# A change to a kernel

A Trainium2 kernel in raw Bass. Each change is traced through the code before it is run; then its result is given, and at the end why.

## The inputs

From the reference program:

~~~python
D_MODEL = 1024
BATCH = 1
SEQ = 1024
DEPTH = 1
D_MIX = D_MODEL
N_BRANCH = 3
LRU_HEADS = 4
LRU_BLOCK = D_MIX // LRU_HEADS
LRU_CONV_WIDTH = 4
LRU_C = 8.0
HGRN_HEADS = 8
HGRN_DK = D_MIX // HGRN_HEADS
HGRN_DV = D_MIX // HGRN_HEADS
HGRN_CHUNK = 64
GATE_CLIP = 30.0
CONF_WIDTH = 31
MEM_LEN = 256
XA_HEADS = 4
XA_HEAD_DIM = D_MODEL // XA_HEADS
D_FF = 4 * D_MODEL
EPS = 1e-6
IN_SPLIT_SIZES = (D_MIX, D_MIX,
                  D_MIX, D_MIX, D_MIX, D_MIX,
                  D_MIX, D_MIX,
                  N_BRANCH * D_MODEL)
N_IN = sum(IN_SPLIT_SIZES)
kernel_name = "hybrid_rglru_hgrn2_conformer_block"
~~~

The reference program's inputs, by name, type and shape:

~~~text
x: float32 [1, 1024, 1024]
mem: float32 [1, 256, 1024]
hgrn_lower_bounds: float32 [1, 1024]
norm_pre_mix: float32 [1, 1024]
norm_post_mix: float32 [1, 1024]
w_in: float32 [1, 1024, 11264]
lru_conv_w: float32 [1, 4, 1024]
lru_conv_b: float32 [1, 1024]
lru_wx: float32 [1, 4, 256, 256]
lru_bx: float32 [1, 1024]
lru_wa: float32 [1, 4, 256, 256]
lru_ba: float32 [1, 1024]
lru_lambda: float32 [1, 1024]
hgrn_norm_g: float32 [1, 128]
conf_dw_w: float32 [1, 31, 1024]
conf_dw_b: float32 [1, 1024]
conf_ln_g: float32 [1, 1024]
conf_ln_b: float32 [1, 1024]
w_branch: float32 [1, 3, 1024, 1024]
w_mix_out: float32 [1, 1024, 1024]
norm_pre_xa: float32 [1, 1024]
norm_post_xa: float32 [1, 1024]
mem_norm_g: float32 [1, 1024]
xa_wq: float32 [1, 1024, 1024]
xa_wkv: float32 [1, 1024, 2048]
xa_wo: float32 [1, 1024, 1024]
norm_pre_mlp: float32 [1, 1024]
norm_post_mlp: float32 [1, 1024]
mlp_w1: float32 [1, 1024, 4096]
mlp_w2: float32 [1, 4096, 1024]
~~~

## The kernel

This version passes the check below. Parts that the changes do not touch are left out, as marked.

~~~python
from contextlib import ExitStack
import concourse.bass as bass
from concourse import mybir
F32 = mybir.dt.float32
F32R = mybir.dt.float32r
U8 = mybir.dt.uint8
ACT = mybir.ActivationFunctionType
ALU = mybir.AluOpType
AX_X = mybir.AxisListType.X
P = 128
D = 1024
T = 1024
M = 256
KB = D // P
# ... lines 15 to 26 left out
XA_SCALE = float(D // XA_HEADS) ** -0.5
# ... lines 28 to 40 left out
N_GATE = N_HG + 4 * KB
N_BR = N_GATE + 3 * KB
N_MIX = N_BR + 2 * 3 * KB
# ... lines 44 to 47 left out
W_BR = N_BR
# ... lines 49 to 53 left out
BR_ORDER = ((0, 0), (1, 0), (0, 1), (1, 1), (2, 0), (2, 1))
# ... lines 55 to 60 left out
    def at(self, ins):
        ins.then_inc(self.sem, 1)
        self.k += 1
        return self.base + self.k
# ... lines 65 to 67 left out
        self.per, self.start, self.before = per, start, self.base + self.k
    def body(self, i):
        self.base, self.k = self.before + (i - self.start) * self.per, 0
    def end(self, n):
        assert self.k == self.per, (self.k, self.per)
        self.base, self.k = self.before + (n - self.start) * self.per, 0
def runs(eng, n, peel=1):
    yield from range(peel)
    with eng.Fori(peel, n) as i:
        yield i
def first(i):
    return type(i) is int and i == 0
def build(nc, xT, memT, wall, lru_gates, params, masks, ident_in, out):
    with ExitStack() as ctx:
        def sem(name):
            return ctx.enter_context(nc.semaphore(name))
        def sems(name, n=2):
            return [sem(f"{name}{i}") for i in range(n)]
        origin = -(-nc.sbuf_base // 64) * 64
        def at(name, offset, shape, dt=F32):
            return nc.alloc_sbuf_tensor_at(name, shape, dt, offset=origin + offset)
        ROW = T * 4
        HROW = HALF * 4
        ident = at("ident", 0, [P, P])
        ones = at("ones", 512, [P, P])
        par = at("par", 1472, [P, KB, NP])
        der = at("der", 1472 + 4 * KB * NP, [P, 16, KB])
        small = at("small", 1472 + 4 * KB * NP + 512, [P, 16])
        WGT = 1472 + 4 * KB * NP + 512 + 64
        w_raw = at("w_raw", WGT, [P, 2, KB, P])
        w_hi = at("w_hi", WGT + 2 * ROW, [P, 2, KB, P], F32R)
        w_lo = at("w_lo", WGT + 4 * ROW, [P, 2, KB, P], F32R)
        w_kv = at("w_kv", WGT + 2 * ROW, [P, 4, KB, P])
        KV_SLOT = (0, 2, 1, 3)
        M0 = N_CONF // 2
        HT = WGT + 6 * ROW
        h_hi = at("h_hi", HT, [P, KB, T], F32R)
        h_lo = at("h_lo", HT + KB * ROW, [P, KB, T], F32R)
        xsq = at("xsq", HT + 14 * ROW, [P, 2, T])
        CONV = HT + 16 * ROW
        PAD = CW - 1
        UB = (T + PAD + 2) * 4
        ub = [at(f"ub{p}", CONV + p * UB, [P, T + PAD]) for p in range(2)]
        sigb = at("sigb", CONV + 2 * UB, [P, T])
        cout = at("cout", CONV + 2 * UB + 3 * ROW, [P, T])
        gbuf = at("gbuf", CONV + 2 * UB + 4 * ROW, [P, T])
        lvmask = at("lvmask", CONV + 2 * UB + 3 * ROW, [P, LEVELS, HALF], U8)
        cmu = at("cmu", CONV + 2 * UB + 5 * ROW, [P, T])
        crs = at("crs", CONV + 2 * UB + 6 * ROW, [P, T])
        ARENA = CONV + 2 * UB + 7 * ROW
        kv_sb = [at(f"kv{i}", CONV + 2 * i * ROW, s, F32R) for i, s in
                 enumerate(([P, KB, M], [P, KB, M], [P, MT, D], [P, MT, D]))]
        macc = [at(f"macc{h}", CONV + h * 4 * ROW, [P, KB, HALF]) for h in range(2)]
        gst = [at(f"gst{i}", ARENA + (18 + i) * ROW, [P, 2, HALF]) for i in range(2)]
        cdev = at("cdev", HT + 8 * ROW, [P, KB, T])
        assert 5 * ROW <= 2 * UB + 3 * ROW
        xx = [at(f"xx{h}", CONV + h * 4 * ROW, [P, KB, HALF]) for h in range(2)]
        sqm = at("sqm", ARENA - ROW, [P, 2, HALF])
        x_sb = at("x_sb", ARENA, [P, KB, T])
        mem = at("mem", ARENA + 8 * ROW, [P, KB, M])
        mem_g = at("mem_g", ARENA + 10 * ROW, [P, KB, M])
        k_t = at("k_t", ARENA + 12 * ROW, [P, 2, M])
        m_rt = at("m_rt", ARENA + 12 * ROW + 2 * M * 4, [P, MT])
        m_id = at("m_id", ARENA + 13 * ROW, [P, MT, P])
        mem_sq = at("mem_sq", ARENA + 14 * ROW, [P, KB, M])
        x_acc = at("x_acc", ARENA + 16 * ROW, [P, T])
        x_r = at("x_r", ARENA + 17 * ROW, [P, T])
        m_acc = at("m_acc", ARENA + 18 * ROW, [P, M])
        m_r = at("m_r", ARENA + 18 * ROW + 1024, [P, M])
        ht = at("ht", ARENA + 14 * ROW, [P, 2, T])
        LXB = (T + 2 * LW) * 4
        lxb = [at(f"lxb{p}", ARENA + p * LXB, [P, T + LW - 1]) for p in range(2)]
        L = ARENA + 2 * LXB
        lxc = at("lxc", L, [P, 2, T])
        lxc_hi = at("lxc_hi", L + 2 * ROW, [P, 2, T], F32R)
        lxc_lo = at("lxc_lo", L + 4 * ROW, [P, 2, T], F32R)
        ltanh = at("ltanh", L + 2 * ROW, [P, 2, T])
        ldec = at("ldec", L + 4 * ROW, [P, 2, T])
        lg_raw = at("lg_raw", L + 6 * ROW, [P, 2, 2, 2 * P])
        lg_hi = at("lg_hi", L + 7 * ROW, [P, 2, 2, 2 * P], F32R)
        lg_lo = at("lg_lo", L + 8 * ROW, [P, 2, 2, 2 * P], F32R)
        lgx = at("lgx", L + 9 * ROW, [P, 2, T])
        lga = at("lga", L + 11 * ROW, [P, 2, T])
        lsq = at("lsq", L + 13 * ROW, [P, 2, T])
        lgel = at("lgel", L + 15 * ROW, [P, 2, T])
        TOP = L + 17 * ROW
        assert origin + TOP <= nc.sbuf_usable_end, (origin + TOP, nc.sbuf_usable_end)
        names = ("zc", "sp", "sn", "f", "b", "k", "q", "qp2", "kp", "kp2", "vt", "vtok", "gg", "attn",
                 "kr", "krt", "qpf", "state", "osq")
        hg = {}
        for i, name in enumerate(names):
            hg[name] = at(f"hg_{name}", ARENA + i * ROW, [P, T])
        hqp = [at(f"hg_qp{i}", ARENA + (7, 19)[i // 2] * ROW + i % 2 * HROW, [P, HALF]) for i in range(4)]
        hkp = [at(f"hg_kp{i}", ARENA + (8 + i // 2) * ROW + i % 2 * HROW, [P, HALF]) for i in range(3)]
        hg["qs"] = at("hg_qs", CONV, [P, T])
        hg["nw"] = at("hg_nw", CONV + 2 * UB + 6 * ROW, [P, T])
        assert ROW <= UB
        hg["oc"] = at("hg_oc", CONV + 2 * UB + ROW, [P, T])
        hg["rt"] = at("hg_rt", CONV + 2 * UB + 2 * ROW, [P, T])
        yb_hi = [at(f"yb_hi{s}", ARENA + s * 8 * ROW, [P, KB, HALF], F32R) for s in range(2)]
        yb_lo = [at(f"yb_lo{s}", ARENA + s * 8 * ROW + 4 * ROW, [P, KB, HALF], F32R) for s in range(2)]
        yst = [at(f"yst{i}", ARENA + (16 + i) * ROW, [P, 2, HALF]) for i in range(2)]
        nt = [at(f"nt{i}", ARENA + (17 - i) * ROW, [P, 2, HALF]) for i in range(2)]
        xs_mix = at("xs_mix", ARENA + 8 * ROW, [P, 4, 2, HALF])
        xs_xa = at("xs_xa", HT + 12 * ROW, [P, 4, 2, HALF])
        xs_end = at("xs_end", HT, [P, 4, 2, HALF])
        xs_of = (xs_mix, xs_mix, xs_xa, xs_xa, xs_xa, xs_end)
        nacc = [at(f"nacc{h}", ARENA + 18 * ROW + h * HROW, [P, HALF]) for h in range(2)]
        rn = [at(f"rn{h}", ARENA + 19 * ROW + h * HROW, [P, HALF]) for h in range(2)]
        assert origin + ARENA + 20 * ROW <= nc.sbuf_usable_end, (origin + ARENA + 20 * ROW, nc.sbuf_usable_end)
        hx_hi = [at(f"hx_hi{h}", HT + h * 8 * ROW, [P, KB, HALF], F32R) for h in range(2)]
        hx_lo = [at(f"hx_lo{h}", HT + h * 8 * ROW + 4 * ROW, [P, KB, HALF], F32R) for h in range(2)]
        kh, kl = (at(f"k_{s}", HT + 2 * i * ROW, [P, KB, M], F32R) for i, s in enumerate(("hi", "lo")))
        vh, vl = (at(f"v_{s}", HT + (4 + 2 * i) * ROW, [P, MT, D], F32R) for i, s in enumerate(("hi", "lo")))
# ... lines 182 to 185 left out
        xa = ctx.enter_context(nc.psum_tensor("xa", [P, T], F32))
        xb = ctx.enter_context(nc.psum_tensor("xb", [P, T], F32))
        cacc = [xa, xb]
# ... lines 189 to 195 left out
        stat = [xa[:, h * HALF:(h + 1) * HALF] for h in range(2)]
# ... lines 197 to 202 left out
        conv_d = dram("conv_d", [KB, P, T])
# ... lines 204 to 206 left out
        x_d = dram("x_d", [D, T])
        branch_d = (lru_d, hgrn_d, conv_d)
        def half_pair(d, t, h):
            return d[bass.ds(t, 2), :, h * HALF:(h + 1) * HALF].rearrange("t p n -> p t n")
# ... lines 211 to 224 left out
        mm_done = sem("mm_done")
        evac = sems("evac")
        dve_step, act_step = sem("dve_step"), sem("act_step")
# ... lines 228 to 234 left out
        conv_done, conv_stored, glu_stored, glu_loaded = sem("conv_done"), sem("conv_stored"), sem("glu_stored"), sems("glu_loaded")
# ... lines 236 to 245 left out
        gate_stored = sems("gate_stored")
        csum_ready, cmean_mm, cmean_ready, cdev_ready, cdev_sq, cvar_ready, cvar_mm, cstd_ready = (
            sem(s) for s in ("csum_ready", "cmean_mm", "cmean_ready", "cdev_ready", "cdev_sq",
                             "cvar_ready", "cvar_mm", "cstd_ready"))
        cdev_loaded, y_loaded = sems("cdev_loaded", KB // 2), sems("y_loaded")
# ... lines 251 to 271 left out
        def _(pe):
# ... lines 273 to 295 left out
            def half_pair(m, r, hi, lo, between=None):
                for u in range(2):
                    if u and between:
                        between()
                    pe.wait_ge(w_split, 2 * (m - M0) + u + 1)
                    pe.wait_ge(evac[u], max(m - 1, N_BR // 2) if type(m) is int else m - 1)
                    product(u, half_bank(u, r), hi, lo).then_inc(mm_done, 1)
            def half_tiles(m0, hi, lo):
                with pe.Fori(m0 // 2, m0 // 2 + 2) as i:
                    for r in range(2):
                        half_pair(2 * i + r, r, hi, lo)
# ... lines 307 to 330 left out
            nc.tensor.matmul(xa[:, 0:M], ones[:], m_acc[:], start=True, stop=True).then_inc(mem_stat, 1)
# ... lines 332 to 351 left out
            with pe.Fori(0, KB // 2) as b:
# ... lines 353 to 359 left out
                for p in range(2):
                    for g, acc in enumerate((xa, xb)):
# ... lines 362 to 389 left out
            def keys_turn(h):
                pe.wait_ge(kr_ready, h)
                pe.wait_ge(vtok_done, h)
                in_order(NCH - 1, lambda slot, ch: nc.tensor.transpose(xa[:, slot], hg["kr"][:, ch], ident[:])).then_inc(ktr_done, 1)
            def chunk_states(h):
                pe.wait_ge(krt_done, h)
                in_order(NCH - 1, lambda slot, ch: nc.tensor.matmul(
                    xa[:, slot], hg["krt"][:, slot], hg["vtok"][:, ch], start=True, stop=True)).then_inc(ds_done, 1)
# ... lines 398 to 407 left out
            def head_stat(h):
                pe.wait_ge(osq_done, h)
                for n in range(2):
                    cols = slice(n * HALF, (n + 1) * HALF)
                    mm = nc.tensor.matmul(xa[:, cols], ones[:], hg["osq"][:, cols], start=True, stop=True)
# ... lines 413 to 424 left out
                half_of(1, 0)
                head_output(h)
                half_of(1, 1).then_inc(mm_done, 1)
                head_stat(h)
            for h in runs(pe, KB):
                m = N_HG // 2 + 2 * h
                if first(h):
                    full_tile(m, 0)
                    full_tile(m, 1)
                else:
                    tiles_beside_tail(m, h)
                take(m + 1, 0)
                half_of(0, 0)
                if first(h):
                    half_of(0, 1).then_inc(mm_done, 1)
                pe.wait_ge(evac[1], m + 1)
                if not first(h):
                    pe.wait_ge(oc_done, h)
                per_chunk(NCH, lambda c, ch: nc.tensor.matmul(
                    xb[:, ch], hg["k"][:, ch], hg["q"][:, ch], start=True, stop=True)).then_inc(diag_done, 1)
                if first(h):
                    take(m + 1, 1)
                    quarter_of(1, 0, 0)
                    level(h, 1)
                else:
                    half_of(0, 1).then_inc(mm_done, 1)
                    level(h, 1)
                    take(m + 1, 1)
                    quarter_of(1, 0, 0)
                level(h, 2)
                quarter_of(1, 0, 1)
                level(h, 3)
                quarter_of(1, 1, 0)
                level(h, 4)
                quarter_of(1, 1, 1).then_inc(mm_done, 1)
                level(h, 5)
                pe.wait_ge(evac[0], m + 2)
                if not first(h):
                    pe.wait_ge(hy_ready, h)
                per_chunk(NCH, lambda c, ch: nc.tensor.transpose(xa[:, ch], hg["vt"][:, ch], ident[:])).then_inc(vtr_done, 1)
            tiles_beside_tail(N_GATE // 2, KB)
            with pe.Fori(N_GATE // 2 + 1, N_BR // 2) as m:
                full_tile(m, 0)
                full_tile(m, 1)
            def all_tokens_sum(acc, ready, count, done):
                pe.wait_ge(ready, count)
                for n in range(2):
                    cols = slice(n * HALF, (n + 1) * HALF)
                    mm = nc.tensor.matmul(xa[:, cols], ones[:], acc[:, cols], start=True, stop=True)
# ... lines 474 to 487 stand in the diff
                pe.wait_ge(nacc_ready[h], q)
                nc.tensor.matmul(stat[h], ones[:], nacc[h][:], start=True, stop=True).then_inc(nstat_done[h], 1)
            def pre_stat(c):
                h, q = c % 2, 2 * (c // 2) + 2
                pe.wait_ge(nacc_ready[h], q)
                nc.tensor.matmul(stat[h], ones[:], nacc[h][:], start=True, stop=True).then_inc(nstat_done[h], 1)
            def half_stage(n0, hi, lo, c=None):
                m = n0 // 2
                half_pair(m, 0, hi, lo, (lambda: post_stat(c)) if c is not None else None)
                for j in range(1, 4):
                    half_pair(m + j, j % 2, hi, lo)
                if c is not None and c < 4:
                    pre_stat(c)
            pe.wait_ge(mg_split, 8)
            half_stage(N_MIX, hx_hi[0], hx_lo[0])
            pe.wait_ge(mg_split, 16)
            half_stage(N_MIX + KB, hx_hi[1], hx_lo[1], 0)
            pe.wait_ge(hx_split, 4)
            half_stage(N_Q, hx_hi[0], hx_lo[0], 1)
            pe.wait_ge(hx_split, 8)
            def scores(i):
                h, hd = divmod(i, XA_HEADS)
                for st in range(ST):
                    c = i * ST + st
                    if c >= ST:
                        pe.wait_ge(exp_done, c - ST + 1)
                    rows = slice(st * P, (st + 1) * P)
                    for k in range(2):
                        t = 2 * hd + k
                        mm = mm3(score_bank(st), yb_hi[h][:, t, rows], yb_lo[h][:, t, rows], kh[:, t], kl[:, t], k == 0, k == 1)
                    mm.then_inc(sc_done, 1)
            def probs_turn(i):
                pe.wait_ge(p_ready, ST * (i + 1))
                for mt in range(MT):
                    for st in range(ST):
                        at0 = mt * HALF + st * P
                        mm = nc.tensor.transpose(xa[:, at0:at0 + P], prob[i % 2][:, st, mt * P:(mt + 1) * P], ident[:])
                mm.then_inc(tr_done, 1)
            def values(i):
                pe.wait_ge(pt_split, i + 1)
                if i == 0:
                    pe.wait_ge(v_loaded, 32)
                    for u in range(2):
                        pe.wait_ge(evac[u], N_WO // 2)
                elif i < 2 * XA_HEADS - 1:
                    pe.wait_ge(o_split, 2 * i)
                for dt in range(2):
                    t = 2 * (i % XA_HEADS) + dt
                    for mt in range(MT):
# ... lines 537 to 547 left out
            for j in range(3):
                half_pair((N_Q + KB) // 2 + j, j % 2, hx_hi[1], hx_lo[1])
            half_pair(N_WO // 2 - 1, 1, hx_hi[1], hx_lo[1], first_scores)
# ... lines 551 to 558 left out
            half_pair(N_WO // 2, 0, yb_hi[0], yb_lo[0], last_but_one)
            values(7)
            pe.wait_ge(o_split, 14)
            for j in range(1, 4):
                half_pair(N_WO // 2 + j, j % 2, yb_hi[0], yb_lo[0])
            pe.wait_ge(o_split, 16)
            half_stage(N_WO + KB, yb_hi[1], yb_lo[1], 2)
            for h in range(2):
                n0 = N_MLP + h * 2 * FFB * KB
                pe.wait_ge(hx_split, 8 + 4 * (h + 1))
                for kind, b in MLP_ORDER:
                    if kind == "up" and b == 0:
                        half_stage(n0, yb_hi[h], yb_lo[h], 3 + h)
                    elif kind == "up":
                        half_tiles(n0 // 2, yb_hi[h], yb_lo[h])
# ... lines 574 to 579 left out
        def _(dve):
            v = nc.vector
            s = Steps(dve, dve_step)
            def done(ins):
                s.wait(s.at(ins))
# ... lines 585 to 588 left out
            def newton(y, t, total, scale):
                done(v.scalar_tensor_tensor(t, total, EPS / scale, t, ALU.add, ALU.mult))
                return v.scalar_tensor_tensor(y, t, 1.5, y, ALU.subtract, ALU.mult)
# ... lines 592 to 616 left out
            done(newton(m_r[:], m_acc[:], xa[:, 0:M], 1.0 / D))
# ... lines 618 to 675 left out
            done(newton(x_r[:], x_acc[:], xb[:], 1.0 / D))
# ... lines 677 to 691 left out
            def conv_taps(src, c, taps, base):
                for j in taps:
                    w = pc(c, CONF_W + j)
                    acc = cacc[j % 2][:]
                    if j == CW - 1:
                        s.wait(base + j - 1)
                        ins = v.scalar_tensor_tensor(cout[:], src[:, j:j + T], w, acc, ALU.mult, ALU.add)
# ... lines 699 to 707 left out
            def cout_free(q, stored):
                if stored:
                    dve.wait_ge(conv_stored, 16 * q)
            def conv_end(q, stored, last, even=cout, odd=cacc[1]):
                s.wait(last)
                add(cout[:], even[:], odd[:]).then_inc(conv_done, 1)
# ... lines 714 to 716 left out
                add(cmu[:], cmu[:], cout[:]).then_inc(csum_ready, 1)
# ... lines 718 to 816 left out
            def states(h):
                dve.wait_ge(ylru_stored, 16 * KB // 2)
                dve.wait_ge(ds_done, h)
                done(v.tensor_copy(hg["state"][:, 0:CHUNK], xa[:, 0:CHUNK]))
                for c in range(1, NCH - 1):
                    ch = slice(c * CHUNK, (c + 1) * CHUNK)
                    end = TIME_ORDER[c] * CHUNK + (CHUNK - 1 if c < NCH // 2 else 0)
                    ins = v.scalar_tensor_tensor(hg["state"][:, ch], hg["state"][:, (c - 1) * CHUNK:c * CHUNK],
                                                 f[:, end:end + 1], xa[:, ch], ALU.mult, ALU.add)
# ... lines 826 to 832 left out
            def normed_output(h, gated):
                dve.wait_ge(hrt_done, h)
                done(newton(hg["rt"][:], hg["nw"][:], xa[:], 1.0 / P))
# ... lines 836 to 892 left out
            with dve.Fori(1, KB) as h:
                s.body(h)
                head(h)
            s.end(KB)
            scores_out(KB - 1, LEVELS)
            states(KB)
            normed_output(KB, gated_output(KB, N_GATE // 2))
            dve.wait_ge(glu_loaded[0], 16)
            cout_free(KB // 2 - 1, True)
            last = conv_taps(ub[1], KB - 2, range(CW), s.base + s.k)
            conv_end(KB // 2 - 1, True, last)
            def centred(p):
                idx, j = divmod(p, 4)
                h = BR_ORDER[idx][1]
                cols = slice(h * HALF, (h + 1) * HALF)
                dve.wait_ge(cdev_ready, KB)
                dve.wait_ge(y_split, p - 1)
                for u in range(2):
                    mul(yst[p % 2][:, u], cdev[:, 2 * j + u, cols], crs[:, cols]).then_inc(y_pre, 1)
            def split_branch(p):
                idx, j = divmod(p, 4)
                dve.wait_ge(y_hi_done, p + 1)
                low(yb_lo[idx % 2][:, 2 * j:2 * j + 2], yst[p % 2][:], yb_hi[idx % 2][:, 2 * j:2 * j + 2]).then_inc(y_split, 1)
            v.memset(ub[0][:, 0:PAD], 0.0)
            done(v.memset(crs[:], 0.0))
            for i in range(KB // 2):
                dve.wait_ge(glu_loaded[1 - i % 2], 16 * ((i + 1) // 2) + 16)
                cout_free(i + KB // 2, True)
                base = s.base + s.k
                if i < KB // 2 - 1:
                    last = conv_taps(ub[i % 2], 2 * i + 1, range(CW), base)
                else:
                    conv_taps(ub[i % 2], 2 * i + 1, range(9), base)
                    split_branch(i - 1)
                    conv_taps(ub[i % 2], 2 * i + 1, range(9, 25), base)
                    split_branch(i)
                    last = conv_taps(ub[i % 2], 2 * i + 1, range(25, CW), base)
                conv_end(i + KB // 2, True, last)
                if 0 < i < KB // 2 - 1:
                    split_branch(i - 1)
            def mixed_low(q):
                h, j = BR_ORDER[q // 4][1], q % 4
                for u in range(2):
                    t = 2 * j + u
                    dve.wait_ge(mg_hi_done, KB * h + t + 1)
                    low(hx_lo[h][:, t], macc[h][:, t], hx_hi[h][:, t]).then_inc(mg_split, 1)
            def deviations(j):
                dve.wait_ge(cdev_loaded[j], 16)
                for u in range(2):
                    t = 2 * j + u
                    sub(cdev[:, t], cmu[:], cdev[:, t]).then_inc(cdev_ready, 1)
            def variance(j):
                for u, buf in enumerate((cout, gbuf)):
                    dve.wait_ge(cdev_sq, 2 * j + u + 1)
                    if j or u:
                        dve.wait_ge(cvar_ready, 2 * j + u)
                    add(crs[:], crs[:], buf[:]).then_inc(cvar_ready, 1)
            for q in range(24):
                idx, j = divmod(q, 4)
                br, h = BR_ORDER[idx]
                m = N_BR // 2 + q
                slot = gst[q % 2]
                if q < 20:
                    if BR_ORDER[idx + 1][0] == 2:
                        centred(q + 4)
                    split_branch(q + 4)
                dve.wait_ge(g_loaded[q % 2], 16 * (q // 2) + 16)
                for u in range(2):
                    dve.wait_ge(mm_done, 2 * m + u + 1)
                    out_ = slot[:, u] if br else macc[h][:, 2 * j + u]
                    mul(out_, half_bank(u, q % 2), slot[:, u]).then_inc(evac[u], 1)
                if br:
                    if br == 2:
                        dve.wait_ge(g_used, sums_to(4 * BR_ORDER.index((1, h)) + j))
                    for u in range(2):
# ... lines 968 to 982 stand in the diff
            def post_sums(c, j):
                h = c % 2
                for u in range(2):
                    t = 2 * j + u
                    if t == 0:
                        continue
                    dve.wait_ge(sq_done, KB * c + t + 1)
                    if t > 1:
                        dve.wait_ge(sum_used, 6 * c + t - 1)
                    if t < KB - 1:
                        add(sums[h], sums[h], sqm[:, u]).then_inc(sum_used, 1)
                    else:
                        add(nacc[h][:], sums[h], sqm[:, u]).then_inc(nacc_ready[h], 1)
            def root(c, q):
                h = c % 2
                dve.wait_ge(nrt_done[h], q)
                done(newton(rn[h][:], nacc[h][:], stat[h], 1.0 / D))
            def residual(c, j):
                h = c % 2
                pair = xx[h][:, 2 * j:2 * j + 2]
                if c < 4:
                    if j == 0:
                        for u in range(2):
                            dve.wait_ge(evac[u], (N_MIX, N_MIX + KB, N_WO, N_WO + KB)[c] // 2 + 4)
                    both = rn[h][:].rearrange("p (o n) -> p o n", o=1).to_broadcast([P, 2, HALF])
                    last = s.at(mul(pair, pair, both))
                else:
                    for u in range(2):
                        t = 2 * j + u
                        last = s.at(scaled(xx[h][:, t], xx[h][:, t], par[:, t, G_POST_MLP:G_POST_MLP + 1], rn[h][:]))
                s.wait(last)
                dve.wait_ge(xs_loaded[j], 16 * (c + 1))
                sub(pair, xs_of[c][:, j], pair).then_inc(x_new, 1)
            def pre_low(c, j):
                h, gain = c % 2, (G_PRE_XA, G_PRE_MLP)[c // 2]
                hi, lo = ((hx_hi, hx_lo), (yb_hi, yb_lo))[c // 2]
                for u in range(2):
                    t = 2 * j + u
                    dve.wait_ge(hn_hi_done, KB * c + t + 1)
                    ins = v.scalar_tensor_tensor(lo[h][:, t], xx[h][:, t], par[:, t, gain:gain + 1], hi[h][:, t].bitcast(F32),
                                                 ALU.mult, ALU.subtract)
                ins.then_inc(hx_split, 1)
            def pre_sums(c, j):
                h = c % 2
                sq = nt[j % 2]
                dve.wait_ge(xnsq_done, 4 * c + j + 1)
                if j == 0:
                    ins = add(sums[h], sq[:, 0], sq[:, 1])
                else:
                    dve.wait_ge(xn_used, 3 * c + j)
                    done(add(sums[h], sums[h], sq[:, 0]))
# ... lines 1034 to 1058 left out
            def query_out(h, t):
                dve.wait_ge(q_hi_done, KB * h + t + 1)
                low(yb_lo[h][:, t], half_bank(t % 2, t // 2 % 2), yb_hi[h][:, t]).then_inc(evac[t % 2], 1)
# ... lines 1062 to 1099 left out
            def value_low(i, dt):
                h, hd = divmod(i, XA_HEADS)
                dve.wait_ge(o_hi_done, 2 * i + dt + 1)
                low(yb_lo[h][:, 2 * hd + dt], value_bank(i, dt), yb_hi[h][:, 2 * hd + dt]).then_inc(o_split, 1)
# ... lines 1104 to 1106 left out
            for i in range(2 * XA_HEADS):
# ... lines 1108 to 1111 left out
                low(pt_lo[:], xa[:].rearrange("p (m n) -> p m n", m=MT), pt_hi[:]).then_inc(pt_split, 1)
# ... lines 1113 to 1192 left out
        def _(act):
            a = nc.scalar
            s = Steps(act, act_step)
            def done(ins):
                s.wait(s.at(ins))
            def copy(out, x, scale=1.0):
                return a.activation(out, x, ACT.Copy, scale=scale)
            def rsqrt(y, t, x, scale):
                done(a.activation(y, x, ACT.Abs_reciprocal_sqrt, bias=eps, scale=scale))
                return a.activation(t, y, ACT.Square, scale=(scale / 2) ** 0.5)
# ... lines 1203 to 1206 left out
            rsqrt(m_r[:], m_acc[:], xa[:, 0:M], 1.0 / D).then_inc(mem_rt, 1)
# ... lines 1208 to 1224 left out
            rsqrt(x_r[:], x_acc[:], xb[:], 1.0 / D).then_inc(x_rt, 1)
# ... lines 1226 to 1245 left out
            for b in runs(act, KB // 2):
# ... lines 1247 to 1259 left out
                for p in range(2):
                    for g, (out_, acc, bias) in enumerate(((lgx, xa, LRU_BX), (lga, xb, LRU_BA))):
# ... lines 1262 to 1273 left out
            def state_keys(h):
                act.wait_ge(ktr_done, h)
                last = (NCH - 1) * CHUNK
                copy(hg["krt"][:, 0:last], xa[:, 0:last]).then_inc(krt_done, 1)
# ... lines 1278 to 1286 left out
            def output_norm(h):
                act.wait_ge(hstat_done, h)
                rsqrt(hg["rt"][:], hg["nw"][:], xa[:], 1.0 / P).then_inc(hrt_done, 1)
            def head(h):
# ... lines 1291 to 1305 left out
                ins.then_inc(evac[0], 1)
                act.wait_ge(lv_ready, LEVELS * h + 1)
                act.wait_ge(mm_done, 2 * m + 4)
                a.activation(hg["sp"][:], ps[1][:], ACT.Sigmoid).then_inc(hsigg, 1)
                act.wait_ge(vtr_done, h + 1)
                copy(hg["vtok"][:], xa[:]).then_inc(vtok_done, 1)
            act.wait_ge(glu_stored, 16 * (KB // 2 + 1))
            head(0)
            s.loop(1, start=1)
            with act.Fori(1, KB) as h:
                s.body(h)
                head(h)
            s.end(KB)
            state_keys(KB)
            def branch_high(p):
                idx, j = divmod(p, 4)
                y = yst[p % 2]
                if BR_ORDER[idx][0] == 2:
                    for u in range(2):
                        act.wait_ge(y_pre, KB * BR_ORDER[idx][1] + 2 * j + u + 1)
                        c = 2 * j + u
                        last = s.at(a.activation(y[:, u], y[:, u], ACT.Silu, bias=pc(c, CONF_LB), scale=pc(c, CONF_G)))
                    s.wait(last)
                else:
                    act.wait_ge(y_loaded[p % 2], 16 * (p // 2 + 1))
                copy(yb_hi[idx % 2][:, 2 * j:2 * j + 2], y[:]).then_inc(y_hi_done, 1)
            for i in range(4):
                for r in range(3):
                    for u, buf in enumerate((sigb, gbuf)):
                        m = N_GATE // 2 + 3 * i + r
                        if r or not first(i):
                            act.wait_ge(gate_stored[u], 48 * i + 16 * r)
                        act.wait_ge(mm_done, 2 * m + u + 1)
                        a.activation(buf[:], ps[u][:], ACT.Sigmoid).then_inc(evac[u], 1)
                        if first(i) and r == 0:
                            (output, output_norm)[u](KB)
                    if r == 1:
                        branch_high(i)
            def mixed_high(q):
                h, j = BR_ORDER[q // 4][1], q % 4
                for u in range(2):
                    t = 2 * j + u
                    act.wait_ge(g_used, sums_to(q - 1) + u + 1)
                    copy(hx_hi[h][:, t], macc[h][:, t]).then_inc(mg_hi_done, 1)
            for q in range(24):
                idx, j = divmod(q, 4)
                if idx and j == 0:
                    act.wait_ge(mm_done, N_BR + KB * idx)
                if q < 20:
                    branch_high(q + 4)
# ... lines 1356 to 1364 stand in the diff
                        else:
                            act.wait_ge(cvar_ready, t - 1)
# ... lines 1367 to 1373 stand in the diff
            def post_evict(c, j):
                h, gain = c % 2, (G_POST_MIX, G_POST_XA)[c // 2]
                m = (N_MIX, N_MIX + KB, N_WO, N_WO + KB)[c] // 2 + j
                if j == 0 and c < 2:
                    act.wait_ge(mg_split, KB * (c + 1))
                elif j == 0:
                    act.wait_ge(hx_split, 4 * (c - 1))
                    act.wait_ge(nacc_ready[h], 2)
                    act.wait_ge(x_stored, 16 * 8)
                for u in range(2):
                    t = 2 * j + u
                    act.wait_ge(mm_done, 2 * m + u + 1)
                    if t > 2:
                        act.wait_ge(sum_used, 6 * c + t - 2)
                    elif t and c:
                        act.wait_ge(nacc_ready[1 - h], 2 * ((c - 1) // 2) + 1)
                    a.activation(sqm[:, u] if t else sums[h], half_bank(u, j % 2), ACT.Square).then_inc(sq_done, 1)
                    a.activation(xx[h][:, t], half_bank(u, j % 2), ACT.Identity, scale=par[:, t, gain:gain + 1]).then_inc(evac[u], 1)
            def norm_root(c, q):
                h = c % 2
                act.wait_ge(nstat_done[h], q)
                rsqrt(rn[h][:], nacc[h][:], stat[h], 1.0 / D).then_inc(nrt_done[h], 1)
            def load_residual(c, j):
                act.dma_start(xs_of[c][:, j], rows_pair(xT if c < 2 else x_d, j, c % 2)).then_inc(xs_loaded[j], 16)
            def new_x(c, j):
                h = c % 2
                act.wait_ge(x_new, 4 * c + j + 1)
                pair = xx[h][:, 2 * j:2 * j + 2]
                if c >= 4:
                    act.dma_start(rows_pair(out, j, h), pair).then_inc(out_stored, 16)
                    return
                act.dma_start(rows_pair(x_d, j, h), pair).then_inc(x_stored, 16)
                if c % 2 == 0:
                    load_residual(c + 1, j)
                gain, hi = (G_PRE_XA, G_PRE_MLP)[c // 2], (hx_hi, yb_hi)[c // 2][h]
                for u in range(2):
                    t = 2 * j + u
                    a.activation(hi[:, t], xx[h][:, t], ACT.Identity, scale=par[:, t, gain:gain + 1]).then_inc(hn_hi_done, 1)
                if j > 1:
                    act.wait_ge(xn_used, 3 * c + j - 1)
                elif c:
                    act.wait_ge(nacc_ready[1 - h], 2 * ((c - 1) // 2) + 2)
                a.activation(nt[j % 2][:], pair, ACT.Square).then_inc(xnsq_done, 1)
            def chain(c, pair):
                q = 2 * (c // 2) + 1
                norm_root(c, q)
                pair(0)
                new_x(c, 0)
                new_x(c, 1)
                if c % 2:
                    pair(1)
                new_x(c, 2)
# ... lines 1426 to 1441 left out
            def query_high(h, t):
                act.wait_ge(mm_done, N_Q + KB * h + t + 1)
                copy(yb_hi[h][:, t], half_bank(t % 2, t // 2 % 2)).then_inc(q_hi_done, 1)
# ... lines 1445 to 1474 left out
            for i in range(2 * XA_HEADS):
# ... lines 1476 to 1479 left out
                copy(pt_hi[:], xa[:].rearrange("p (m n) -> p m n", m=MT)).then_inc(pt_hi_done, 1)
                if i + 2 < 2 * XA_HEADS:
                    exponentials(i + 2)
                for dt in range(2):
                    act.wait_ge(pv_done, 2 * i + dt + 1)
                    copy(yb_hi[h][:, 2 * hd + dt], value_bank(i, dt)).then_inc(o_hi_done, 1)
# ... lines 1486 to 1542 left out
        def _(sp):
            def weights(m, u, shift=0):
                if type(m) is not int or m > M0:
                    sp.wait_ge(w_split, 2 * (m - M0) + u - 1)
                sp.dma_start(w_raw[:, u], wall[bass.ds(2 * m + u - shift, 1)].rearrange("o p n -> p (o n)")).then_inc(w_loaded[u], 16)
            def weight_tiles(n0, n1, shift=0):
                with sp.Fori(n0 // 2, n1 // 2) as m:
                    for u in range(2):
                        weights(m, u, shift)
            def weights_of(m, q):
                weights(m + q // 2, q % 2)
# ... lines 1554 to 1572 left out
            def conf_store(i):
# ... lines 1574 to 1576 left out
                sp.dma_start(one(conv_d, 2 * i - 2), cout[:]).then_inc(conv_stored, 16)
# ... lines 1578 to 1614 left out
            for h in runs(sp, KB):
                m = N_HG // 2 + 2 * h
                for q in range(4):
                    weights_of(m, q)
                if first(h):
                    lru_store(KB // 2)
                    sp.wait_ge(conv_stored, 16 * (KB // 2 - 1))
                    sp.dma_start(lvmask[:].rearrange("p l n -> p (l n)").bitcast(F32), masks).then_inc(mask_in, 16)
                    sp.wait_ge(glu_stored, 16 * (KB // 2 + 1))
                    sp.dma_start(ub[1][:, PAD:], one(glu_d, KB // 2)).then_inc(glu_loaded[0], 16)
                else:
                    hgrn_store(h)
                    sp.sem_inc(hy_free, 1)
            def gate_store(m):
                for u, buf in enumerate((sigb, gbuf)):
                    sp.wait_ge(evac[u], m)
                    sp.dma_start(one(gate_d, 2 * m - 2 + u - N_GATE), buf[:]).then_inc(gate_stored[u], 16)
            def load_branch(p):
                idx, j = divmod(p, 4)
                if p >= 2:
                    sp.wait_ge(y_split, p - 1)
                sp.dma_start(yst[p % 2][:], half_pair(branch_d[BR_ORDER[idx][0]], 2 * j, BR_ORDER[idx][1])).then_inc(y_loaded[p % 2], 16)
            def odd_conv_store(i):
                sp.wait_ge(conv_done, KB // 2 + i)
                sp.dma_start(one(conv_d, 2 * i - 1), cout[:]).then_inc(conv_stored, 16)
            def load_glu(i):
                sp.dma_start(ub[i % 2][:, PAD:], one(glu_d, i)).then_inc(glu_loaded[1 - i % 2], 16)
            sp.wait_ge(evac[1], N_GATE // 2 - 1)
            load_glu(0)
            for g in range(12):
                m = N_GATE // 2 + g
                for u in range(2):
                    weights(m, u)
                if g:
                    gate_store(m)
                if g == 2:
                    hgrn_store(KB)
                    load_branch(0)
                    load_branch(1)
                if g == 4:
                    sp.wait_ge(conv_done, KB // 2)
                    sp.dma_start(one(conv_d, KB - 2), cout[:]).then_inc(conv_stored, 16)
                    load_glu(1)
                if g in (6, 8, 10):
                    i = g // 2 - 2
                    odd_conv_store(i)
                    if i > 1:
                        load_branch(i)
                    if i < 3:
                        load_glu(i + 1)
            for q in range(24):
                idx, j = divmod(q, 4)
# ... lines 1667 to 1674 stand in the diff
                elif q > 1:
                    if BR_ORDER[(q - 2) // 4][0]:
                        sp.wait_ge(g_used, sums_to(q - 2))
                    else:
# ... lines 1679 to 1690 stand in the diff
                    load_branch(q + 5)
            shift = 24
            for n in (N_MIX, N_MIX + KB, N_Q):
                shift += KB if n == N_MIX + KB else 0
                weight_tiles(n, n + KB, shift)
            shift += KB
            kv_in = ((kh, k_loaded), (kl, k_loaded), (vh, v_loaded), (vl, v_loaded))
            for t in range(KB):
                weights((N_Q + KB) // 2 + t // 2, t % 2, shift)
                if t == KB // 2:
                    sp.wait_ge(mm_done, N_Q + KB)
                if t >= KB // 2:
                    q = t - KB // 2
                    buf, loaded = kv_in[q]
                    sp.dma_start(buf[:].bitcast(F32).rearrange("p a b -> p (a b)"), kv_d[q]).then_inc(loaded, 16)
            weight_tiles(N_WO, N_WO + KB, shift)
            weight_tiles(N_WO + KB, N_MLP, shift + KB)
            shift += KB
            weight_tiles(N_MLP, N_MLP + 2 * FFB * KB, shift)
            weight_tiles(N_MLP + 2 * FFB * KB, N_END, shift + 2 * FFB * KB)
            sp.wait_ge(out_stored, 16 * 8)
def kernel(x, mem, hgrn_lower_bounds, norm_pre_mix, norm_post_mix, w_in, lru_conv_w, lru_conv_b, lru_wx, lru_bx,
           lru_wa, lru_ba, lru_lambda, hgrn_norm_g, conf_dw_w, conf_dw_b, conf_ln_g, conf_ln_b, w_branch, w_mix_out,
           norm_pre_xa, norm_post_xa, mem_norm_g, xa_wq, xa_wkv, xa_wo, norm_pre_mlp, norm_post_mlp, mlp_w1, mlp_w2):
    import numpy as np
    import concourse.bacc as bacc
    from concourse.bass_utils import run_bass_kernel_spmd
    f32 = np.float32
    def tiles(w):
        w = np.asarray(w, f32)
        return w.reshape(KB, P, -1, P).transpose(2, 1, 0, 3).reshape(-1, P, KB * P)
    win = tiles(np.asarray(w_in)[0]).reshape(-1, KB, P, KB * P)
    lx, ly, hq, hf, hi, hgate, ca, cg = (win[i] for i in range(8))
    wk, wv = np.asarray(xa_wkv)[0][:, :D], np.asarray(xa_wkv)[0][:, D:]
    wv = np.asarray(wv, f32).reshape(KB // 2, 2, P, 2, HALF).transpose(3, 0, 2, 1, 4).reshape(KB, P, KB * P)
    wall = [tiles(wk), wv]
    for c in range(KB):
        wall += [cg[c:c + 1], ca[c:c + 1]]
    for b in range(KB // 2):
        wall += [lx[2 * b:2 * b + 2], ly[2 * b:2 * b + 2]]
    for h in range(KB):
        wall += [w[h:h + 1] for w in (hf, hq, hi, hgate)]
    wall += [win[8 + i] for i in range(3)]
    wall += [tiles(np.asarray(w_branch)[0, i]) for i in range(3)]
    wall += [tiles(np.asarray(w)[0]) for w in (w_mix_out, xa_wq, xa_wo)]
    w1, w2 = np.asarray(mlp_w1)[0], np.asarray(mlp_w2)[0]
    for kind, b in MLP_ORDER:
        block = slice(b * D, (b + 1) * D)
        wall.append(tiles(w1[:, block] if kind == "up" else w2[block]))
# ... lines 1740 to 1762 left out
    out = nc.dram_tensor("out", [D, T], F32, kind="ExternalOutput").ap()
# ... lines 1764 to 1766 left out
~~~

## The check

Each version is built for the chip and then run in the instruction-level simulator with its race detector on. The run must end, and the outputs must be finite and agree with the reference within bounds. A version can fail by a data race, a semaphore race, a deadlock, NaN or inf, wrong values, a read of memory that it has not written, or a refusal by the build. The simulator fills memory that was never written with NaN and refuses most reads of bytes that still belong to an earlier tile. The race detector takes semaphore waits and drains, with what follows from them, as order. Queue order serves between TensorE's matmuls and transposes, except in the row-tile case below; on another engine it does not order a compute instruction's write after an earlier compute instruction's read, whatever the distance. It also counts as data races, when nothing orders them, two engines on one PSUM bank and 32-partition quadrant, reads included; two matmuls from different row tiles of one tiling mode into one bank and quadrant; and two Pool instructions in which different Q7 cores both read or both write the same 16 partitions, the cores being counted from each operand's start partition. A wait on an engine's compute instruction covers its earlier compute instructions. Most reads of SBUF or PSUM bytes last written under another tensor's name are refused, padding included.

## Change 1, to the kernel above

~~~diff
--- before.py
+++ after.py
@@ -474,14 +474,14 @@
                 mm.then_inc(done, 1)
             for i in range(6):
                 pe.wait_ge(y_split, 4 * (i + 1))
-                if i > 1:
+                if i not in (0, 2):
                     half_tiles((N_BR + KB * i) // 2, yb_hi[i % 2], yb_lo[i % 2])
                     continue
                 for j in range(4):
-                    half_pair(N_BR // 2 + 4 * i + j, j % 2, yb_hi[i], yb_lo[i])
+                    half_pair(N_BR // 2 + 4 * i + j, j % 2, yb_hi[i % 2], yb_lo[i % 2])
                     if i == 0 and j == 0:
                         all_tokens_sum(cmu, csum_ready, KB, cmean_mm)
-                    if i == 1 and j == 2:
+                    if i == 2 and j == 1:
                         all_tokens_sum(crs, cvar_ready, KB, cvar_mm)
             def post_stat(c):
                 h, q = c % 2, 2 * (c // 2) + 1
@@ -968,15 +968,15 @@
                         dve.wait_ge(evac[u], m + 1)
                         t = 2 * j + u
                         add(macc[h][:, t], macc[h][:, t], slot[:, u]).then_inc(g_used, 1)
-                if 0 < q < 5:
+                if q in (1, 3, 5, 7):
                     if q == 1:
                         dve.wait_ge(cmean_ready, 1)
-                    deviations(q - 1)
-                if 1 < q < 6:
-                    variance(q - 2)
+                    deviations(q // 2)
+                if q in (2, 4, 6, 8):
+                    variance(q // 2 - 1)
                 if q and BR_ORDER[(q - 1) // 4][0] == 2:
                     mixed_low(q - 1)
-                if q == 7:
+                if q == 10:
                     dve.wait_ge(cstd_ready, 1)
                     done(newton(crs[:], cout[:], xa[:], 1.0 / D))
             mixed_low(23)
@@ -1356,9 +1356,9 @@
                 if q == 0:
                     act.wait_ge(cmean_mm, 1)
                     copy(cmu[:], xa[:], 1.0 / D).then_inc(cmean_ready, 1)
-                if 0 < q < 5:
+                if q in (1, 3, 5, 7):
                     for u, buf in enumerate((cout, gbuf)):
-                        t = 2 * q - 2 + u
+                        t = q - 1 + u
                         act.wait_ge(cdev_ready, t + 1)
                         if q == 1:
                             act.wait_ge((conv_stored, gate_stored[1])[u], (16 * KB, 16 * 3 * KB // 2)[u])
@@ -1367,7 +1367,7 @@
                         a.activation(buf[:], cdev[:, t], ACT.Square).then_inc(cdev_sq, 1)
                 if q and BR_ORDER[(q - 1) // 4][0] == 2:
                     mixed_high(q - 1)
-                if q == 7:
+                if q == 10:
                     act.wait_ge(cvar_mm, 1)
                     rsqrt(crs[:], cout[:], xa[:], 1.0 / D).then_inc(cstd_ready, 1)
             mixed_high(23)
@@ -1667,8 +1667,10 @@
                 br, h = BR_ORDER[idx]
                 m = N_BR // 2 + q
                 for u in range(2):
-                    weights(m, u, KB * (idx - br))
+                    if q != 1 or u:
+                        weights(m, u, KB * (idx - br))
                 if q == 0:
+                    weights(m + 1, 0, KB * (idx - br))
                     gate_store(m)
                     for u in range(2):
                         sp.wait_ge(gate_stored[u], 16 * 3 * KB // 2)
@@ -1679,12 +1681,12 @@
                         for u in range(2):
                             sp.wait_ge(evac[u], m - 1)
                 sp.dma_start(gst[q % 2][:], half_pair(gate_d, KB * br + 2 * j, h)).then_inc(g_loaded[q % 2], 16)
+                if q in (1, 3, 5, 7):
+                    sp.wait_ge(conv_stored, 16 * (KB - (q == 1)))
+                    t = q - 1
+                    sp.dma_start(cdev[:, t:t + 2], conv_d[t:t + 2].rearrange("t p n -> p t n")).then_inc(cdev_loaded[q // 2], 16)
                 if q == 1:
                     odd_conv_store(KB // 2)
-                    sp.wait_ge(conv_stored, 16 * KB)
-                if 0 < q < 5:
-                    t = 2 * q - 2
-                    sp.dma_start(cdev[:, t:t + 2], conv_d[t:t + 2].rearrange("t p n -> p t n")).then_inc(cdev_loaded[q - 1], 16)
                 if q == 0:
                     load_branch(4)
                 if q + 5 < 16:
~~~

### Trace

1. Hunks in order.
 - PE: for i = 1 the Python loop becomes `half_tiles`; i = 2 becomes the Python loop; `yb_hi[i]` becomes `yb_hi[i % 2]`. The `crs` sum into xa moves from tile pair q = 6 to q = 9 (cvar_ready, cvar_mm).
 - DVE: `deviations` moves to q = 1, 3, 5, 7, `variance` to q = 2, 4, 6, 8, and the newton on `crs`/`cout` from q = 7 to q = 10.
 - ACT: the squares into `cout`/`gbuf` move to q = 1, 3, 5, 7; `rsqrt(crs, cout, xa)` moves from q = 7 to q = 10.
 - SP: weight (m+1, 0) is issued at q = 0 instead of q = 1.
 - SP: the cdev loads move to q = 1, 3, 5, 7, and the first is placed before `odd_conv_store(KB // 2)` with a wait of 112.

2. PE indices. For i = 1, `half_tiles((N_BR + 8) // 2)` starts at m = N_BR//2 + 4 and covers four pairs with r = 0, 1, 0, 1, the same parity as `j % 2`. Its register form waits `evac[u] >= m - 1`, and `max(m - 1, N_BR // 2)` picks that value for m - N_BR//2 >= 4. For i = 2, `i % 2` gives slot 0, which matches DVE's `yb_lo[idx % 2]`. This hunk's tile mapping closes.

3. Does the moved PE sum deadlock? After pair q = 9, PE waits for cvar_ready >= 8. DVE increments it in `variance(0..3)` at q = 2, 4, 6, 8, giving 2, 4, 6, 8. DVE's mul at q = 8 needs only mm_done of pair 8, already issued. `variance(3)` needs cdev_sq = 8, which ACT gives at q = 7 from `cdev_ready` 8 (`deviations(3)`, DVE q = 7). ACT waits cvar_mm at q = 10, and DVE waits cstd_ready at q = 10 after its mul. No cycle.

4. Square indices. `t = q - 1 + u` gives 0,1 / 2,3 / 4,5 / 6,7, matching `deviations(q // 2)` with j = 0..3. In `else: act.wait_ge(cvar_ready, t - 1)`, q = 3 and t = 2 needs cvar_ready 1, given at DVE q = 2. At q = 7, t = 7 needs 6, given at DVE q = 6. Buffer reuse closes.

5. SP first load. Seven conv stores precede q = 1: three even ones, `KB - 2`, and three odd ones, 7 * 16 = 112. The eighth is issued only afterwards, so 112 means all seven are complete. The load takes conv_d tiles 0 and 1, while the late store writes tile 7. The later loads wait for 128. ACT's first write to `cout` still waits `conv_stored` 16 * KB. Closed.

6. SP weight. At q = 0, `weights(m + 1, 0)` waits w_split >= 2(m - M0) + 1, meaning tile (m, 0) has been split out of `w_raw[:, 0]`. At q = 1 only u = 1 is issued, so the order stays (m,0), (m,1), (m+1,0), (m+1,1). The last gate evacuations need 176 = 11 stores per buffer, and `gate_store` ran for g = 1..11 before this point. No new cycle appears in the printed lines.

7. Do later users of `crs` still see it in time? `centred(p)` first runs at q = 12, where BR_ORDER[4][0] == 2. The newton ends at q = 10. Closed.

8. What else lives in the bytes of `cout` at q = 10? ROW = 4096 and UB = (1024 + 30 + 2) * 4 = 4224, so 2 * UB = 8448. `cout` sits at CONV + 8448 + 12288 = CONV + 20736, up to CONV + 24832. `gbuf` runs 24832..28928 and `cmu` 28928..33024. `crs` begins at 33024.

9. `macc[1]` sits at CONV + 16384, with eight tiles of 2048 bytes, up to CONV + 32768. Its tiles 2 and 3 are 20480..24576, inside `cout` from 20736. Tile 4 is 24576..26624, which overlaps the end of `cout` and then `gbuf`. Question: when are they written? In BR_ORDER, idx 2 is (0, 1), so q = 8..11 has br = 0, h = 1, and `out_ = ... macc[h][:, 2 * j + u]` with `mul(out_, ...)`. At q = 8 that is tiles 0, 1 (16384..20480), clear of `cout`. At q = 9 it is tiles 2, 3, and at q = 10 tiles 4, 5.

10. The variance reads against those writes. `variance(3)` reads `cout` with u = 0, and its u = 1 add waits `cvar_ready` 7, so the `cout` read is complete before q = 9. The `gbuf` read gives cvar_ready 8, which PE awaits before pair 10, and the mul at q = 10 waits for pair 10. These close.

11. The ACT write at q = 10: `rsqrt(crs[:], cout[:], xa[:], ...)` ends with `a.activation(t, y, ACT.Square, ...)`, where t = `cout`, all 4096 bytes per partition. Is it ordered with DVE's muls at q = 9? ACT waits cvar_mm, which PE raises after pair 9 and cvar_ready 8. The latter comes from DVE q = 8, so it does not cover the mul of q = 9. DVE's mul waits mm_done of pair 9 and `g_loaded`, neither raised by ACT's rsqrt.

12. Other routes from DVE to ACT: `branch_high(14)` at q = 10 waits y_loaded[0], whose SP load waits `y_split, 13`, given by `split_branch(12)` at DVE q = 8. That again precedes the q = 9 mul. Conversely, DVE q = 9 needs `y_hi_done` 14, from ACT q = 9, which precedes the rsqrt. No wait orders the two writes. The mul at q = 10 into tile 4 also comes before DVE's `cstd_ready` wait, so it too is unordered with the `cout` write.

13. Consequence if the ACT write lands last: tiles 2 and 3 of `macc[1]` are replaced by scratch, and the add at q = 13 reads bytes last written under the name `cout`. With the old placement at q = 7 the scratch use ended before q = 8. The Trainium skill's architecture page says unsynchronised engines accessing the same memory are a hazard.

14. Weighing: the PE, SP and index changes close. The moved rsqrt/newton uses `cout` as scratch after `macc[1]` has begun to fill those bytes. The two writes are unordered on every schedule, and a wrong-name read or clobbered values would only follow later. The forecast is a data race between ACT's write of `cout` and DVE's write of `macc[1]`.

Verdict before the run: it fails with a data race (chance of passing: 4 in 100).

### Result

The version failed with a data race.

~~~text
RaceCondition: Single-core race (core 0)
WRITE(cout_64) without proper synchronization with prior op WRITE(macc1_74) which is DVE instruction #1033, but this WRITE is only synchronized with DVE instructions through #1031.
Prior Instruction I-8260 : DVE TensorTensor wait:S[mm_done]>=123 out=[dt.float32@macc1_74_set+1024:[[4096, 128], [1, 512]]] in=[dt.float32@ps0_set+512:[[1024, 128], [1, 512]], dt.float32@gst1_76_set:[[1024, 128], [1, 512]]] op=AluOpType.mult  update:S[evac0]++1
Current Instruction I-10698 : ACT Activation wait:S[act_step]>=20 out=[dt.float32@cout_64_set:[[1024, 128], [1, 1024]]] in=[dt.float32@crs_68_set:[[1024, 128], [1, 1024]], 0, 0.02209708691207961, 0] func=ActivationFunctionType.Square  update:S[cstd_ready]++1
~~~

## Trying a fix

Step 11 found it: `macc1_74_set+1024` is tile 2, DVE's #1033 at q = 9; ACT's Square into `cout_64` is synchronised only through #1031. The scratch needs bytes unused at q = 10: `cmu`, last read at q = 7, next overwritten at q = 11, keeps the moved placement.

~~~diff
--- before.py
+++ after.py
@@ -979,5 +979,5 @@
                 if q == 10:
                     dve.wait_ge(cstd_ready, 1)
-                    done(newton(crs[:], cout[:], xa[:], 1.0 / D))
+                    done(newton(crs[:], cmu[:], xa[:], 1.0 / D))
             mixed_low(23)
             def post_sums(c, j):
@@ -1370,5 +1370,5 @@
                 if q == 10:
                     act.wait_ge(cvar_mm, 1)
-                    rsqrt(crs[:], cout[:], xa[:], 1.0 / D).then_inc(cstd_ready, 1)
+                    rsqrt(crs[:], cmu[:], xa[:], 1.0 / D).then_inc(cstd_ready, 1)
             mixed_high(23)
             def post_evict(c, j):
~~~

`cdev_ready` 8, awaited by ACT at q = 7, covers the last reads of `cmu`. The new risk is its overlap with `macc[1]` tiles 6 and 7, from CONV + 28672. DVE writes those at q = 11, after `cstd_ready` and the completed newton; tiles 4 and 5 end at 28672, below `cmu` at 28928. No counts or space change. A fault after q = 10 could still show, but the printed orders close. Chance of passing: 93 in 100.

The patched version passed the check.

The pass confirms that `cmu` can hold the scratch at q = 10, in the simulator; the patched version was not run on a chip. The patch cures the fault without adding a wait: it moves the scratch to bytes that `macc[1]` takes only at q = 11, after the newton has completed. It gives up no part of the change: the sum, the roots and the loads stay where the change put them. That no left-out line uses `cmu` between q = 7 and q = 11 cannot be read from the printed code; the pass supports it. No hunk was tested alone.

## Why change 1 failed

The deciding rule is that a write into scratch must be ordered with every other engine's access to the same bytes, and must not fall while they hold another buffer's live data. BR_ORDER[2] = (0, 1) sets the limit: from q = 8, DVE fills `macc[1]`, and from q = 9 that takes in bytes of `cout`.

In the passing kernel q = 7 protected these lines: both scratch writes ended before DVE's q = 8.

A chip would be harmed (not run): even in a lucky order, DVE's own newton writes `cout` after its muls of q = 9 and q = 10 and destroys `macc[1]` data.

The trace in hindsight. The right cause was reached. Steps 8 to 12 decided it: the byte ranges, the write of `macc[1]` at q = 9, and the missing route from that mul to ACT.

Step 3 is false in "needs only mm_done of pair 8": the mul also waits g_loaded[0] >= 80, and `split_branch(12)` before it waits y_hi_done 13. The finding of no cycle stands.

Step 13 is false in "tiles 2 and 3 of `macc[1]` are replaced": `cout` spares tile 2's first 256 bytes and takes tile 4's first 256. It also ties the damage to ACT's write landing last, though DVE's newton writes `cout` after those muls anyway.

The pass of the patched version, which keeps every other hunk, supports the closings on PE order, SP loads and semaphore counts in the simulator. Step 5 leaned on the left-out calls of `conf_store`.

To carry over. When a calculation moves later in a pipelined loop, compute the byte range of its scratch as well as its operands, and list every alias written between the old place and the new one, or after the new one without waiting for it. Include writes on the same engine, which can be ordered, and so no race, yet still destructive.
